# A change to a kernel

A Trainium2 kernel in raw Bass. Each change is traced through the code before it is run; then its result is given, and at the end why.

## The inputs

From the reference program:

~~~python
D_MODEL = 1024
BATCH = 1
SEQ = 1024
DEPTH = 2
N_HEADS_A = 8
HEAD_DIM_A = 64
ROT_DIM = HEAD_DIM_A // 4
ROPE_THETA = 500000.0
DILATED_BRANCHES = ((128, 1), (512, 4), (2048, 16))
N_HEADS_B = 4
DV_B = 128
DK_B = DV_B // 2
GATE_RANK = 16
GATE_TAU = 16.0
GLA_CHUNK = 64
D_SGU = D_MODEL
N_GROUPS_C = 8
GROUP_C = D_SGU // N_GROUPS_C
SGU_CHUNK = 128
D_FF = 2816
CONV_W = 3
A_WIDTH = N_HEADS_A * HEAD_DIM_A
B_QK = N_HEADS_B * DK_B
B_V = N_HEADS_B * DV_B
AB_SPLITS = (A_WIDTH, A_WIDTH, A_WIDTH, B_QK, B_QK, B_V, B_V, GATE_RANK)
W_IN_AB = 3 * A_WIDTH + 2 * B_QK + 2 * B_V + GATE_RANK
NEG = -1e30
EPS = 1e-6
kernel_name = 'hybrid_dilated_gla_sgu_convffn'
_drawn_inputs = setup_inputs
def setup_inputs(seed: int = 0) -> dict:
    key = jax.random.key(seed)
    ks = jax.random.split(key, 24)
    f32 = jnp.float32
    n_even = (DEPTH + 1) // 2
    n_odd = DEPTH // 2
    out_scale = (2 * DEPTH) ** -0.5
    def normal(k, shape, scale):
        return jax.random.normal(k, shape, f32) * scale
    def gain(k, shape):
        return 1.0 + 0.02 * jax.random.normal(k, shape, f32)
    x = normal(ks[0], (BATCH, SEQ, D_MODEL), 1.0)
    positions = (jnp.arange(SEQ, dtype=jnp.int32)[None, :]
                 + jax.random.randint(ks[1], (BATCH, 1), 0, 4096, dtype=jnp.int32))
    return {
        'x': x,
        'positions': positions,
        'norm_mix': gain(ks[2], (DEPTH, D_MODEL)),
        'norm_ffn': gain(ks[3], (DEPTH, D_MODEL)),
        'w_in_ab': normal(ks[4], (n_even, D_MODEL, W_IN_AB), D_MODEL ** -0.5),
        'w_gate_up': normal(ks[5], (n_even, GATE_RANK, B_QK), GATE_RANK ** -0.5),
        'b_gate_up': normal(ks[6], (n_even, B_QK), 0.1),
        'g_out_b': gain(ks[7], (n_even, DV_B)),
        'w_out_ab': normal(ks[8], (n_even, D_MODEL, D_MODEL), D_MODEL ** -0.5 * out_scale),
        'w_in_c': normal(ks[9], (n_odd, D_MODEL, 2 * D_SGU), D_MODEL ** -0.5),
        'g_sgu': gain(ks[10], (n_odd, D_SGU)),
        'w_spatial': normal(ks[11], (n_odd, N_GROUPS_C, SGU_CHUNK, SGU_CHUNK), SGU_CHUNK ** -0.5),
        'b_spatial': 1.0 + normal(ks[12], (n_odd, N_GROUPS_C, SGU_CHUNK), 0.05),
        'w_out_c': normal(ks[13], (n_odd, D_SGU, D_MODEL), D_SGU ** -0.5 * out_scale),
        'w_up': normal(ks[14], (DEPTH, D_MODEL, 2 * D_FF), D_MODEL ** -0.5),
        'conv_w': normal(ks[15], (DEPTH, CONV_W, 2 * D_FF), CONV_W ** -0.5),
        'conv_b': normal(ks[16], (DEPTH, 2 * D_FF), 0.01),
        'w_down': normal(ks[17], (DEPTH, D_FF, D_MODEL), D_FF ** -0.5 * out_scale),
        'norm_final': gain(ks[18], (D_MODEL,)),
    }
def setup_inputs(seed=0):
    import zlib
    import numpy as np
    out = dict(_drawn_inputs(seed))
    spreads = {}
    factors = {'norm_mix': 4.26,
     'norm_ffn': 5.096,
     'b_gate_up': 5.397,
     'g_out_b': 8.0,
     'g_sgu': 8.0,
     'b_spatial': 3.925,
     'conv_b': 8.0,
     'norm_final': 2.896}
    for name, (base, spread) in spreads.items():
        noise = np.random.default_rng([zlib.crc32(name.encode()), seed]).standard_normal(out[name].shape)
        drawn = base * np.exp(spread * noise) if base else spread * noise
        out[name] = jnp.asarray(drawn.astype(out[name].dtype))
    for name, factor in factors.items():
        out[name] = (out[name] * factor).astype(out[name].dtype)
    return out
~~~

## The kernel

This version passes the check below. Parts that the changes do not touch are left out, as marked.

~~~python
from collections import namedtuple
from contextlib import ExitStack
import numpy as np
import concourse.bass as bass
from concourse import mybir
F32 = mybir.dt.float32
F32R = mybir.dt.float32r
I32 = mybir.dt.int32
U32 = mybir.dt.uint32
ALU = mybir.AluOpType
ACT = mybir.ActivationFunctionType
P = 128
D = 1024
S = 1024
# ... lines 15 to 20 left out
NCH = S // CH
# ... lines 22 to 25 left out
EPS = 1e-6
# ... lines 27 to 63 left out
def build(nc, xT, pos, consts, logmul, gains, wgu, bgu, wgl, w_in, w_out, w_u, w_v, w_outc, wsT, bsp,
          w_up, w_dn, conv, outT):
    with ExitStack() as ctx:
# ... lines 67 to 117 left out
        b_k = [sb("b_k0", 88, [P, S]), sb("b_k1", scr[0], [P, S])]
        b_q = [sb("b_q0", 92, [P, S]), sb("b_q1", scr[1], [P, S])]
        b_cum, b_e = sb("b_cum", scr[2], [P, S]), sb("b_e", scr[3], [P, S])
# ... lines 121 to 125 left out
        b_st = sb("b_st", 144, [P, NCH, P])
        b_att = sb("b_att", 172, [P, S])
        b_v = sb("b_v", 180, [P, S])
# ... lines 129 to 178 left out
        class Bsem:
            def __init__(self):
                self.ready = sem("b_result_ready")
                self.free = sem("b_result_taken")
# ... lines 183 to 185 left out
                self.min = sem("b_min")
# ... lines 187 to 189 left out
                self.state = sem("b_state")
                self.zero = sem("b_scores_zeroed")
                self.osq = [sem("b_out0_squared"), sem("b_out1_squared")]
                self.oe = [sem("b_out0_ln_exp"), sem("b_out1_ln_exp")]
                self.o = [sem("b_out0_steps"), sem("b_out1_steps")]
        B = Bsem()
        class Asem:
            def __init__(self):
                self.half = sem("a_first_half_projected")
                self.vt = sem("a_v_transposed")
                self.free = sem("a_proj_taken")
# ... lines 201 to 268 left out
        class Csem:
            def __init__(self):
# ... lines 271 to 279 left out
                self.ready = sem("c_result_ready")
                self.free = sem("c_result_taken")
# ... lines 282 to 413 left out
        def _(pool):
            def split(parity, loaded, slot, done, *free):
                pool.wait_ge(s_wdma[parity], loaded)
                for s_free, count in free:
# ... lines 418 to 423 left out
            def plain(n, slot, *free):
                split(n % 2, 16 * (n // 2 + 1), slot, n + 2, *free)
            def looped(n0, i, per, slot, *free):
                split(n0 % 2, i * (8 * per) + 16 * (n0 // 2 + 1), slot, i * per + (n0 + 2), *free)
# ... lines 428 to 439 left out
            def ffn(F, layer, res, norm):
# ... lines 441 to 451 left out
                for p in range(1, FT):
# ... lines 453 to 474 left out
                    pool.tensor_tensor(sums[:, 1, :], a21, a22, ALU.add).then_inc(F.sum.sem, 1)
# ... lines 476 to 486 left out
                    pool.wait_ge(*past(F.draw[n % 4], 16 * (n // 4 + 1)))
                    if n < 8:
                        pool.wait_ge(*past(F.prod, products(FT - 1, (P2, P5, P3, P4)[n // 2])))
                    else:
                        pool.wait_ge(*past(F.dk, n - 7))
                    pool.tensor_tensor(down_weight(w_hi, n), down_raw(n), ones[:, 0:1].to_broadcast([P, HALF]), ALU.mult
                                       ).then_inc(F.dhi.sem, 1)
                    pool.wait_ge(*past(F.dhi, n + 1))
                    pool.tensor_tensor(down_weight(w_lo, n), down_raw(n), down_weight(w_hi, n).bitcast(F32),
                                       ALU.subtract).then_inc(F.dlo.sem, 1)
            ffn(f0, 0, R_F0, norms[1])
            for t in range(4):
                plain(N_V + t, SLOT[t], past(f0.dk, DOWN - 6 + 2 * t))
            for t in range(4):
                plain(N_V + 4 + t, SLOT[t], (C.slot, t + 1) if t < 3 else (s_proj, R_V + ST))
            for m in range(KT):
                plain(N_CU + m, CU_SLOT[m % 2], (C.slot, 4 + m) if m < 2 else (s_proj, R_CU + m - 1))
            plain(N_WOC, WOC_SLOT[0], (C.slot, 6))
            plain(N_WOC + 1, WOC_SLOT[1], (s_proj, R_CU))
            with pool.Fori(0, (KT - 2) // 2) as i:
                for t in range(2):
                    looped(N_WOC + 2 + t, i, 2, WOC_SLOT[t], (s_proj, i * 2 + (R_WOC + t + 1)))
            ffn(f1, 1, R_F1, norms[3])
        def kv_col(c):
# ... lines 511 to 522 stand in the diff
        def b_out(kind, bp, a=0):
            slot = B_SEQ[b_index(kind, bp, a)][3]
            return ps[:, 2 * slot:2 * slot + 2, :].rearrange("p b n -> p (b n)")
        def b_count(kind, bp, a=0):
            n = b_index(kind, bp, a)
            projected = sum(r[0] in PROJECTED for r in B_SEQ[:n + 1])
            return (s_proj, projected) if kind in PROJECTED else (B.ready, n + 1 - projected)
        def b_taken(n):
            kind, bp, a, _ = B_SEQ[n]
# ... lines 532 to 537 stand in the diff
        V0, V1, T0, T1, K0, Q0, K1, Q1 = range(8)
        def unit(U):
            return U // 16, U % 16 // 2, U % 2
        def groups(qt):
            return range(0, qt + 1, 4)
        def groups_before(U):
            return sum(len(groups(unit(v)[1])) for v in range(U))
        PIECES = ((5, 5, 4, 4, 4, 4, 3, 3, 3, 3, 2, 2, 2, 2, 2, 2),) * 2 + (
                  (4, 4, 4, 4, 3, 3, 3, 3, 2, 2, 2, 2, 2, 2, 1, 1), (2, 2, 2, 2) + (0,) * 12)
        WO_START = 7
        def pieces_of(U):
            hp, u = U // 16, U % 16
            target, first = (hp + 1, 0) if hp < NHP - 1 else (hp, 50 - sum(PIECES[hp]))
            first += sum(PIECES[hp][:u])
            return [(target, first + j) for j in range(PIECES[hp][u])]
        def parts_of(U):
            last = (7, 15, 16, 17, 25, 33, 41, 49)
            return [(target, last.index(j)) for target, j in pieces_of(U) if j in last]
        WO_ORDER = (4, 5, 6, 7, 0, 1, 2, 3)
        @block.tensor
        def _(pe):
            def cross(out_of, act_hi_k, act_lo_k, wh, wl, k, first, last):
                out = out_of
                ins = None
                for h in range(2):
# ... lines 563 to 594 left out
            def b_project(kind, bp, a=0):
                slot_free(kind, bp, a)
                tile = N_B + 6 * bp + {"k": 0, "q": 1, "v": 2, "r": 4}[kind] + a
                project(b_out(kind, bp, a), tile % 2, tile + 1)
            def gate(bp):
                slot_free("g", bp)
                pe.wait_ge(B.glt, 1)
                pe.wait_ge(s_tab, 16 * 6)
                for st in range(ST):
                    ins = pe.matmul(b_out("g", bp)[:, st * P:(st + 1) * P], glT[0:17, st * P:(st + 1) * P],
                                    wgu_sb[0:17, bp * P:(bp + 1) * P], start=True, stop=True)
                ins.then_inc(B.ready, 1)
            def cumulate(bp):
                slot_free("cum", bp)
                pe.wait_ge(B.la, bp + 1)
                for st in range(ST):
                    ins = pe.matmul(b_out("cum", bp)[:, st * P:(st + 1) * P], b_la[:, st, :], cst[:, C_U:C_U + P],
                                    start=True, stop=True)
                ins.then_inc(B.ready, 1)
            def kd_transposes(bp):
                slot_free("kd", bp)
                pe.wait_ge(B.dec, 6 * bp + 2)
                for st in range(ST):
                    ins = pe.transpose(b_out("kd", bp)[:, st * P:(st + 1) * P], b_kd[:, st * P:(st + 1) * P], ident)
                ins.then_inc(B.ready, 1)
            def bv_transposes(bp, h):
                slot_free("vt", bp, h)
                pe.wait_ge(*b_taken(b_index("v", bp, h)))
                for st in range(ST):
                    ins = pe.transpose(b_out("vt", bp, h)[:, st * P:(st + 1) * P], b_vt[:, h, st * P:(st + 1) * P], ident)
                ins.then_inc(B.ready, 1)
            def chunk_kv(bp, g):
                slot_free("kv", bp, g)
                pe.wait_ge(*b_taken(b_index("vt", bp, 1)))
                for c in range(4 if g < 3 else 3):
                    n = 4 * g + c
                    rows = slice(CH * (n % 2), CH * (n % 2) + CH)
                    col = kv_col(c)
                    ins = pe.matmul(b_out("kv", bp, g)[:, col:col + 256], b_kdn[rows, n // 2, :], b_vn[rows, n // 2, :],
                                    start=True, stop=True)
                ins.then_inc(B.ready, 1)
            def chunk_scores(bp):
                slot_free("att", bp, 0)
                slot_free("att", bp, 1)
                pe.wait_ge(B.dec, 6 * bp + 6)
                for st in range(ST):
                    cols = slice(st * P, (st + 1) * P)
                    for h in range(2):
                        rows = slice(64 * h, 64 * h + 64)
                        ins = pe.matmul(b_out("att", bp, h)[:, cols], b_k[bp][rows, cols], b_q[bp][rows, cols],
                                        start=True, stop=True)
                        if st == ST - 1:
                            ins.then_inc(B.ready, 1)
            def chunk_out(bp):
                slot_free("o", bp, 0)
                slot_free("o", bp, 1)
                pe.wait_ge(B.state, 31 * bp + 31)
                pe.wait_ge(*b_taken(b_index("att", bp, 1)))
                for st in range(ST):
# ... lines 654 to 657 left out
                    for n in (2 * st, 2 * st + 1):
                        for h in range(2):
                            rows = slice(64 * h, 64 * h + 64)
                            ins = pe.matmul(b_out("o", bp, h)[:, n * CH:(n + 1) * CH], b_st[rows, n, :],
                                            b_qe[rows, n * CH:(n + 1) * CH], start=False, stop=True, skip_group_check=True)
                            if n == NCH - 1:
                                ins.then_inc(B.ready, 1)
            def out_squares(bp, h):
                slot_free("ss", bp, h)
                pe.wait_ge(B.osq[h], bp + 1)
                t = b_v if h == 0 else b_att
                for c in range(2):
                    ins = pe.matmul(b_out("ss", bp, h)[:, c * HALF:(c + 1) * HALF], ones[:], t[:, c * HALF:(c + 1) * HALF],
                                    start=True, stop=True)
                ins.then_inc(B.ready, 1)
            pe.wait_ge(s_wgl, 1)
            for k in range(KT + 1):
                if k < KT:
                    pe.wait_ge(*past(norms[0].lo, k + 1))
                    ins = cross(ps[0:16, 2:4, :].rearrange("p b n -> p (b n)"), act_hi[:, k, :], act_lo[:, k, :],
                                wgl_hi[:, k, :], wgl_lo[:, k, :], k, k == 0, k == KT - 1)
                    if k == KT - 1:
                        ins.then_inc(B.gl, 1)
                if k == 1:
                    pe.wait_ge(s_wsplit, N_B + 1)
                if k >= 1:
                    wcols = slice((k - 1) * P, k * P)
                    ins = cross(b_out("k", 0), act_hi[:, k - 1, :], act_lo[:, k - 1, :], w_hi[:, 0, wcols],
                                w_lo[:, 0, wcols], k - 1, k == 1, k == KT)
            ins.then_inc(s_proj, 1)
            pe.wait_ge(s_setup, 1)
            sum_squares(norms[0], slot2(2))
            b_project("q", 0)
            pe.wait_ge(*past(norms[0].var, 1))
            b_project("v", 0, 0)
            gate(0)
            b_project("v", 0, 1)
            cumulate(0)
            b_project("r", 0, 0)
            kd_transposes(0)
# ... lines 698 to 713 stand in the diff
            kd_transposes(1)
            bv_transposes(1, 0)
            bv_transposes(1, 1)
            b_project("r", 1, 1)
            def half_tile(hp, t, h, bank, k):
                n = N_A + 3 * hp + t
                if k == 0:
                    pe.wait_ge(s_wsplit, n + 1)
                out, cols, wcols = ps[:, bank, :], slice(h * HALF, (h + 1) * HALF), slice(k * P, (k + 1) * P)
                pe.matmul(out, w_hi[:, n % 2, wcols], act_hi[:, k, cols], start=(k == 0), stop=False)
                pe.matmul(out, w_hi[:, n % 2, wcols], act_lo[:, k, cols], start=False, stop=False)
                ins = pe.matmul(out, w_lo[:, n % 2, wcols], act_hi[:, k, cols], start=False, stop=(k == KT - 1))
                if k == KT - 1:
                    ins.then_inc(A.half if h == 0 else s_proj, 1)
            def v_transposes(hp, h):
                pe.wait_ge(A.free, 6 * hp + 1 + h)
                for st in range(4 * h, 4 * h + 4):
                    ins = pe.transpose(ps[:, h, (st % 4) * P:(st % 4 + 1) * P], a_vt[:, st * P:(st + 1) * P], ident)
                ins.then_inc(A.vt, 1)
            def piece(hp, j):
                if j < 16:
                    part, k = j // 8, j % 8
                elif j < 18:
                    part, k = T0 + j - 16, 0
                else:
                    part, k = K0 + (j - 18) // 8, (j - 18) % 8
                if part == V0 or part == V1:
                    if k == 0 and hp:
                        pe.wait_ge(A.free, 6 * hp - 1 + part)
# ... lines 743 to 749 left out
                else:
                    if k == 0:
                        pe.wait_ge(A.free, 6 * hp + 3 + part - K1)
# ... lines 753 to 811 left out
            for g in range(3):
                chunk_kv(1, g)
            pe.wait_ge(*b_taken(b_index("kd", 1)))
            for j in range(8):
                piece(0, j)
            chunk_kv(1, 3)
# ... lines 818 to 858 left out
            def residual(O, base, first):
                for m in range(first, KT):
                    if m >= 4:
                        pe.wait_ge(O.added, m - 3)
                    elif O is WOC:
                        pe.wait_ge(C.free, 13 + m)
# ... lines 865 to 1026 left out
            def c_u(r, m):
                if r >= 4:
                    pe.wait_ge(C.free, r - 3)
# ... lines 1030 to 1036 left out
            for g in range(KT):
                r = 2 + g
                if r >= 4:
                    pe.wait_ge(C.free, r - 3)
                for n in range(ST):
                    ins = pe.matmul(slot2(r)[:, n * P:(n + 1) * P], vs[:, g, n, :], wst[:, g, :], start=True, stop=True)
                ins.then_inc(C.ready, 1)
# ... lines 1044 to 1048 left out
        def _(dve):
            def carry_wait(j):
                dve.memset(carry[:, j:j + 1], 0.0)
            def norm_var(norm, psum):
                dve.wait_ge(*past(norm.sum, 1))
                dve.tensor_scalar(sq[:, 0, :], psum, 1.0 / D, EPS, ALU.mult, ALU.add).then_inc(norm.var.sem, 1)
            def norm_refine(norm):
# ... lines 1056 to 1061 left out
                dve.scalar_tensor_tensor(rstd[:], v, 1.5, rstd[:], ALU.add, ALU.mult).then_inc(norm.rstd.sem, 1)
            def accumulate(norm, k):
# ... lines 1064 to 1068 left out
                dve.tensor_tensor(acc[:], acc[:], sq[:, k % 2, :], ALU.add).then_inc(norm.acc.sem, 1)
# ... lines 1070 to 1090 left out
            def angles():
# ... lines 1092 to 1094 left out
                step(dve.tensor_scalar(r_n[:], r_a[:], 1.0 / TWO_PI, MAGIC, ALU.mult, ALU.add))
                step(dve.tensor_scalar(r_n[:], r_n[:], -MAGIC, None, ALU.add))
            def reduce_angles():
                for part in PI_PARTS:
                    step(dve.scalar_tensor_tensor(r_a[:], r_n[:], -part, r_a[:], ALU.mult, ALU.add))
                step(dve.tensor_scalar(r_a[:], r_a[:], 3.1415925, -3.1415925, ALU.min, ALU.max))
            def rope_tables():
                dve.wait_ge(s_rope_a, 2)
                step(dve.scalar_tensor_tensor(ropeC[:], r_r[:], -2.0, r_r[:], ALU.mult, ALU.mult))
                step(dve.scalar_tensor_tensor(ropeC[:], ropeC[:], 1.0, rstd[:], ALU.add, ALU.mult))
                step(dve.scalar_tensor_tensor(ropeS[:], ropeS[:], cst[:, C_SGN:C_SGN + 1], rstd[:], ALU.mult, ALU.mult))
            def ready(kind, bp, a=0):
                dve.wait_ge(*b_count(kind, bp, a))
                return b_out(kind, bp, a)
            def chunks(t):
                return t.rearrange("p (n c) -> p n c", c=CH)
            def at(t, c):
                return chunks(t)[:, :, c:c + 1].to_broadcast([P, NCH, CH])
            def take_kq(kind, bp):
                out = (b_k if kind == "k" else b_q)[bp]
                dve.tensor_tensor(out[:], ready(kind, bp), rstd[:], ALU.mult).then_inc(B.free, 1)
            def take_bv(bp, h):
                if bp:
                    dve.wait_ge(*b_count("vt", bp - 1, 1))
                dve.tensor_tensor(b_vt[:, h, :], ready("v", bp, h), rstd[:], ALU.mult).then_inc(B.free, 1)
            def log_sigmoid(bp):
                g = ready("g", bp)
                dve.tensor_scalar(b_cum[:], g, 0.0, None, ALU.min).then_inc(B.min, 1)
                dve.wait_ge(B.min, bp + 1)
                dve.scalar_tensor_tensor(b_e[:], b_cum[:], 2.0, g, ALU.mult, ALU.subtract).then_inc(B.free, 1)
            def log_decay(bp):
                dve.wait_ge(B.e, 6 * bp + 2)
                dve.tensor_tensor(b_la[:].rearrange("p a b -> p (a b)"), b_cum[:], b_e[:], ALU.subtract).then_inc(B.la, 1)
            def decays(bp):
                dve.tensor_copy(b_cum[:], ready("cum", bp)).then_inc(B.free, 1)
                dve.wait_ge(*b_taken(b_index("cum", bp)))
                dve.tensor_tensor(chunks(b_e[:]), at(b_cum[:], CH - 1), chunks(b_cum[:]), ALU.subtract).then_inc(B.dec, 1)
                dve.wait_ge(B.e, 6 * bp + 3)
                dve.tensor_tensor(b_kd[:], b_k[bp][:], b_e[:], ALU.mult).then_inc(B.dec, 1)
                dve.wait_ge(B.dec, 6 * bp + 2)
# ... lines 1135 to 1140 stand in the diff
                dve.tensor_tensor(oT[:, 4 + 2 * bp + h, :], ready("r", bp, h), rstd[:], ALU.mult).then_inc(B.free, 1)
            def take_by_position(bp):
                dve.tensor_copy(b_kdn[:].rearrange("p a b -> p (a b)"), ready("kd", bp)).then_inc(B.free, 1)
                for h in range(2):
                    dve.tensor_copy(b_vn[:, :, h * P:(h + 1) * P], ready("vt", bp, h).rearrange("p (a b) -> p a b", b=P)
                                    ).then_inc(B.free, 1)
            def scan(bp, g):
                if g == 0:
                    dve.memset(b_st[:, 0, :], 0.0).then_inc(B.state, 1)
# ... lines 1150 to 1158 stand in the diff
            def zero_scores(bp):
                dve.wait_ge(B.state, 31 * bp + 31)
                dve.memset(b_att[:], 0.0).then_inc(B.zero, 1)
                dve.memset(b_cum[:], 0.0).then_inc(B.zero, 1)
                dve.wait_ge(B.zero, 2 * bp + 2)
            def mask_scores(bp, h):
                out, att = ready("att", bp, h), b_att if h == 0 else b_cum
                for c in range(ST):
                    ins = dve.copy_predicated(att[:, c * P:(c + 1) * P], cst[:, C_M64:C_M64 + P].bitcast(U32),
                                              out[:, c * P:(c + 1) * P])
                ins.then_inc(B.free, 1)
# ... lines 1170 to 1189 stand in the diff
                else:
                    dve.wait_ge(B.silu, 2 * bp + h + 1)
                    r = oT[:, 4 + 2 * bp + h, :]
                    dve.tensor_tensor(r, o[:], r, ALU.mult).then_inc(B.o[h], 1)
            take_kq("k", 0)
            take_kq("q", 0)
            take_bv(0, 0)
            log_sigmoid(0)
# ... lines 1198 to 1230 stand in the diff
                cols = slice(h * HALF, (h + 1) * HALF)
                if h == 0:
                    dve.wait_ge(A.half, 3 * hp + 1)
                    if hp:
                        dve.wait_ge(A.vn, 2 * hp)
                else:
                    dve.wait_ge(s_proj, R_A + 3 * hp + 1)
                dve.tensor_tensor(a_vt[:, cols], ps[:, h, :], rstd[:, cols], ALU.mult).then_inc(A.free, 1)
            def rope(hp, is_q, h, stage):
                cols, n = slice(h * HALF, (h + 1) * HALF), 4 * hp + 2 * h + is_q
                psum = ps[:, is_q, :]
                hi, lo = ((a_qh[hp % 2], a_ql[hp % 2]) if is_q else (a_kh[hp % 2], a_kl[hp]))
                sh, out = a_sh[hp > 0][:, 0:HALF], a_sh[hp > 0][:, HALF:S]
                if stage == 0:
                    if h == 0:
                        dve.wait_ge(A.half, 3 * hp + 2 + is_q)
                    else:
                        dve.wait_ge(s_proj, R_A + 3 * hp + 2 + is_q)
                    if n:
                        dve.wait_ge(A.rope, 5 * n)
                    dve.stream_shuffle(sh, psum, [(j + 8) % 16 if j < 16 else j for j in range(32)]).then_inc(A.rope, 1)
                    dve.tensor_tensor(out, psum, ropeC[:, cols], ALU.mult).then_inc(A.free, 1)
                    dve.wait_ge(A.rope, 5 * n + 1)
                    dve.tensor_tensor(sh, sh, ropeS[:, cols], ALU.mult).then_inc(A.rope, 1)
                    return
                dve.wait_ge(A.free, 6 * hp + 3 + 2 * h + is_q)
                dve.wait_ge(A.rope, 5 * n + 2)
                dve.tensor_tensor(out, out, sh, ALU.add).then_inc(A.rope, 1)
# ... lines 1259 to 1262 left out
            def top(U):
# ... lines 1264 to 1269 left out
                dve.tensor_tensor_reduce(a_s[:, U % 3, 0:keys], slot2(1 + U % 2)[:, 0:keys], lmul[:, S - keys:S],
                                         -A_SCALE, 1e30, ALU.add, ALU.min, tiny[:, 8 + U % 4:9 + U % 4]).then_inc(A.max, 1)
# ... lines 1272 to 1297 left out
            for g in range(3):
                scan(1, g)
            take_part(0, V0)
            scan(1, 3)
# ... lines 1302 to 1315 left out
            for U in range(UNITS):
# ... lines 1317 to 1321 left out
                if U < 5:
                    for n in (2 * U, 2 * U + 1):
                        out_step(1, 1 - n // 5, n % 5)
# ... lines 1325 to 1337 left out
            def residual(O, res, norm, F, layer):
# ... lines 1339 to 1360 left out
                for m in range(KT):
# ... lines 1362 to 1364 left out
                    dve.tensor_tensor(x[:, m, :], x[:, m, :], slot2(m), ALU.add).then_inc(O.added, 1)
# ... lines 1366 to 1384 left out
            def ffn(F, layer, norm, nxt, last):
# ... lines 1386 to 1388 left out
                def taps(p, t):
# ... lines 1390 to 1392 left out
                    dve.scalar_tensor_tensor(fc[:, 1:S], fz[:, t, 0:S - 1], cw[:, layer, tile, 1:2], fc[:, 1:S],
                                             ALU.mult, ALU.add).then_inc(F.tap.sem, 1)
                    dve.wait_ge(*past(F.tap, 2 * tile + 1))
                    dve.scalar_tensor_tensor(fc[:, 2:S], fz[:, t, 0:S - 2], cw[:, layer, tile, 0:1], fc[:, 2:S],
                                             ALU.mult, ALU.add).then_inc(F.tap.sem, 1)
                def gate(p):
                    dve.wait_ge(*past(F.tap, 4 * p + 4))
                    dve.wait_ge(*past(F.silu, p + 1))
                    if p >= 2:
                        dve.wait_ge(*past(F.kept[p % 2], 16 * (p // 2)))
                    elif p == 0:
                        for m in range(4, 6):
                            dve.wait_ge(s_x[m], 48 + 32 * layer)
                    dve.tensor_tensor(gst[:, p % 2, :], fs[:], slot2(3), ALU.mult).then_inc(F.gated.sem, 1)
# ... lines 1407 to 1412 left out
                def pair(p):
                    dve.wait_ge(*past(F.prod, products(p, P2)))
                    dve.wait_ge(*past(F.snap, 3 * p - 2))
                    dve.tensor_tensor(fz[:, 0, 0:HALF], ps[:, 3, :], snap[:, 0, :], ALU.add).then_inc(F.ev.sem, 1)
                    gate(p - 1)
# ... lines 1418 to 1421 left out
                    dve.tensor_tensor(fz[:, 1, HALF:S], ps[:, p % 2, :], snap[:, 2, :], ALU.add).then_inc(F.ev.sem, 1)
# ... lines 1423 to 1427 left out
                    dve.tensor_tensor(fz[:, 0, HALF:S], ps[:, 2, :], snap[:, 1, :], ALU.add).then_inc(F.ev.sem, 1)
# ... lines 1429 to 1436 left out
                def add(m):
# ... lines 1438 to 1441 left out
                    dve.tensor_tensor(x[:, m, :], x[:, m, :], slot2(m), ALU.add).then_inc(F.xadd.sem, 1)
# ... lines 1443 to 1449 left out
                gate(FT - 1)
                for n in range(3, DOWN):
                    g_low(n)
                    if n == FT + 4:
                        for m in range(4):
                            add(m)
# ... lines 1456 to 1461 left out
                for m in range(4, KT):
                    add(m)
# ... lines 1464 to 1475 left out
            dve.tensor_tensor(v8, sums[:, 0:8], sums[:, 8:16], ALU.add).then_inc(C.t, 1)
            dve.wait_ge(C.t, 1)
            dve.tensor_scalar(v8, v8, 1.0 / D, EPS, ALU.mult, ALU.add).then_inc(C.t, 1)
# ... lines 1479 to 1483 left out
            dve.scalar_tensor_tensor(y8, t8, 1.5, y8, ALU.add, ALU.mult).then_inc(C.t, 1)
# ... lines 1485 to 1487 left out
            def c_scale(r, m):
# ... lines 1489 to 1491 left out
                dve.tensor_tensor(cz[:, m % 2, :], slot2(r), rstd[:], ALU.mult).then_inc(C.free, 1)
# ... lines 1493 to 1498 left out
            for g in range(KT):
                r = 2 + g
                dve.wait_ge(C.ready, g + 1)
                dve.scalar_tensor_tensor(vs[:, g, :, :], slot2(r).rearrange("p (a b) -> p a b", b=P),
                                         gain[:, G_SGU + g:G_SGU + g + 1],
                                         bspb[:, None, g * P:(g + 1) * P].to_broadcast([P, ST, P]),
                                         ALU.mult, ALU.add).then_inc(C.free, 1)
            dve.wait_ge(C.free, 10)
# ... lines 1507 to 1518 left out
            def last_add(h, m):
                cols = LAST[h]
                dve.wait_ge(*past(f1.dres, 3 + 4 * h + m - 3))
                dve.tensor_tensor(x[:, m, cols], x[:, m, cols], slot2(m)[:, cols], ALU.add).then_inc(L[h].added, 1)
            def last_accumulate(h, m):
# ... lines 1524 to 1526 left out
                dve.tensor_tensor(acc[:, cols], acc[:, cols], sq[:, m % 2, cols], ALU.add).then_inc(L[h].acc, 1)
            def last_var(h):
                dve.wait_ge(L[h].sum, 1)
                dve.tensor_scalar(sq[:, 0, LAST[h]], ps[:, h, :], 1.0 / D, EPS, ALU.mult, ALU.add).then_inc(L[h].step, 1)
            def last_refine(h):
# ... lines 1532 to 1537 left out
                dve.scalar_tensor_tensor(y, v, 1.5, y, ALU.add, ALU.mult).then_inc(L[h].step, 1)
# ... lines 1539 to 1553 left out
                        last_scale(0, range(3))
                    elif h and m == 6:
                        last_scale(0, range(3, 5))
                last_accumulate(h, KT - 1)
            last_var(1)
            last_scale(0, range(5, KT))
            last_refine(1)
            last_scale(1, range(KT))
        @block.scalar
        def _(act):
            def guess(norm):
                act.wait_ge(*past(norm.var, 1))
                act.activation(rstd[:], sq[:, 0, :], ACT.Ln).then_inc(norm.ln.sem, 1)
                act.wait_ge(*past(norm.ln, 1))
                act.activation(rstd[:], rstd[:], ACT.Exp, scale=-0.5).then_inc(norm.exp.sem, 1)
            def high(norm, k):
                act.activation(act_hi[:, k, :], x[:, k, :], ACT.Copy, scale=gain[:, norm.col + k:norm.col + k + 1]
                               ).then_inc(norm.hi.sem, 1)
            def square(norm, k):
                if k >= 3:
                    act.wait_ge(*past(norm.acc, k - 2))
                act.activation(sq[:, k % 2, :] if k else acc[:], x[:, k, :], ACT.Square).then_inc(norm.sq.sem, 1)
            act.wait_ge(s_cst, 16)
            for k in range(KT):
                act.wait_ge(s_x[k], 16)
# ... lines 1579 to 1589 stand in the diff
                act.activation(b_v[:], b_e[:], ACT.Exp).then_inc(B.e, 1)
                act.wait_ge(B.e, 6 * bp + 4)
                act.activation(b_e[:], b_e[:], ACT.Exp, scale=-1.0).then_inc(B.e, 1)
                act.activation(b_cum[:], b_cum[:], ACT.Exp).then_inc(B.e, 1)
            def b_silu(bp, h):
                act.wait_ge(*b_taken(b_index("r", bp, h)))
                r = oT[:, 4 + 2 * bp + h, :]
                act.activation(r, r, ACT.Silu).then_inc(B.silu, 1)
            def b_square(bp, h):
                act.wait_ge(*b_taken(b_index("o", bp, h)))
                act.activation((b_v if h == 0 else b_att)[:], (b_k if h == 0 else b_q)[bp][:], ACT.Square
                               ).then_inc(B.osq[h], 1)
# ... lines 1602 to 1610 stand in the diff
            b_square(0, 0)
            b_square(0, 1)
# ... lines 1613 to 1620 stand in the diff
            def take_vn(hp, h):
                act.wait_ge(A.vt, 2 * hp + h + 1)
                if hp >= 2:
                    act.wait_ge(A.pv, 16 * (hp - 1))
                act.activation(a_vn[hp % 2][:, 4 * h:4 * h + 4, :].rearrange("p a b -> p (a b)"), ps[:, h, :], ACT.Copy
                               ).then_inc(A.vn, 1)
            def exp(U):
                keys = (unit(U)[1] + 1) * P
                act.wait_ge(A.max, U + 1)
                if U >= 4:
                    act.wait_ge(A.rl, U - 3)
                act.activation(a_s[:, U % 3, 0:keys], a_s[:, U % 3, 0:keys], ACT.Exp, scale=-1.0,
                               bias=tiny[:, 8 + U % 4:9 + U % 4], accum_out=tiny[:, 12 + U % 4:13 + U % 4]
                               ).then_inc(A.e, 1)
            def take(U, gi):
                n = min(4, unit(U)[1] + 1 - 4 * gi)
                act.wait_ge(A.pt, groups_before(U) + gi + 1)
                if U >= 2:
                    act.wait_ge(A.pv, U - 1)
                act.activation(a_pt[:, U % 2, 4 * gi * P:(4 * gi + n) * P], ps[:, 6, 0:n * P], ACT.Copy).then_inc(A.ptf, 1)
            def split_high(O, k):
                src = oT[:, k, :] if O is WO else vs[:, k, :, :].rearrange("p a b -> p (a b)")
                act.activation(act_hi[:, k, :], src, ACT.Copy).then_inc(O.hi, 1)
            take_vn(0, 0)
            take_vn(0, 1)
            b_square(1, 0)
# ... lines 1647 to 1654 stand in the diff
                    take(U, gi)
                if U + 2 < UNITS:
                    exp(U + 2)
                for target, part in parts_of(U):
                    if part == T0 or part == T1:
                        take_vn(target, part - T0)
                kk = U - 16 * (NHP - 1) - WO_START + 2
                if 0 <= kk < KT - 1:
                    if kk == 0:
                        act.wait_ge(s_proj, R_WO)
                        act.wait_ge(B.o[0], 10)
                        act.wait_ge(B.o[1], 10)
                    if WO_ORDER[kk] == NHP - 2:
                        act.wait_ge(A.of, 8 * (NHP - 1))
                    split_high(WO, WO_ORDER[kk])
            act.wait_ge(A.of, UNITS // 2)
            split_high(WO, NHP - 1)
            for k in range(KT):
                act.dma_start(x[:, k, :], xT[k]).then_inc(s_x[k], 16)
            def residual(O, res, norm, F, layer):
                def gain_x(out, j, k):
                    act.wait_ge(*past(F.tadd, 4 * j))
                    act.activation(out[:], x[:, k, :], ACT.Copy, scale=gain[:, norm.col + k:norm.col + k + 1]
                                   ).then_inc(F.xg.sem, 1)
# ... lines 1679 to 1813 left out
            act.activation(tiny[:, 52:60], tiny[:, 44:52], ACT.Ln).then_inc(C.ta, 1)
            act.wait_ge(C.ta, 1)
            act.activation(tiny[:, 52:60], tiny[:, 52:60], ACT.Exp, scale=-0.5).then_inc(C.ta, 1)
            for m in range(KT - 1):
                act.wait_ge(C.free, m + 1 if m < 2 else 8 + m + 1)
# ... lines 1819 to 1823 left out
            act.wait_ge(C.free, 8 + KT)
# ... lines 1825 to 1830 left out
            def last_guess(h):
                y = rstd[:, LAST[h]]
                act.wait_ge(L[h].step, 1)
                act.activation(y, sq[:, 0, LAST[h]], ACT.Ln).then_inc(L[h].guess, 1)
# ... lines 1835 to 1894 left out
~~~

## The check

Each version is built for the chip and then run in the instruction-level simulator with its race detector on. The run must end, and the outputs must be finite and agree with the reference within bounds. A version can fail by a data race, a semaphore race, a deadlock, NaN or inf, wrong values, a read of memory that it has not written, or a refusal by the build. The simulator fills memory that was never written with NaN and refuses most reads of bytes that still belong to an earlier tile. The race detector takes semaphore waits and drains, with what follows from them, as order. Queue order serves between TensorE's matmuls and transposes, except in the row-tile case below; on another engine it does not order a compute instruction's write after an earlier compute instruction's read, whatever the distance. It also counts as data races, when nothing orders them, two engines on one PSUM bank and 32-partition quadrant, reads included; two matmuls from different row tiles of one tiling mode into one bank and quadrant; and two Pool instructions in which different Q7 cores both read or both write the same 16 partitions, the cores being counted from each operand's start partition. A wait on an engine's compute instruction covers its earlier compute instructions. Most reads of SBUF or PSUM bytes last written under another tensor's name are refused, padding included.

## Change 1, to the kernel above

~~~diff
--- before.py
+++ after.py
@@ -511,12 +511,12 @@
             return (c % 2) * HALF + (c // 2) * 256
         B_SEQ = (("k", 0, 0, 0), ("q", 0, 0, 3), ("v", 0, 0, 2), ("g", 0, 0, 1), ("v", 0, 1, 0), ("cum", 0, 0, 3),
                  ("r", 0, 0, 2), ("kd", 0, 0, 1), ("vt", 0, 0, 0), ("vt", 0, 1, 3), ("r", 0, 1, 2),
-                 ("kv", 0, 0, 1), ("kv", 0, 1, 0), ("kv", 0, 2, 3), ("kv", 0, 3, 2), ("att", 0, 0, 1), ("att", 0, 1, 0),
-                 ("k", 1, 0, 3), ("o", 0, 0, 2), ("o", 0, 1, 1), ("q", 1, 0, 0), ("ss", 0, 0, 3), ("ss", 0, 1, 2),
-                 ("v", 1, 0, 1), ("g", 1, 0, 0), ("v", 1, 1, 3), ("cum", 1, 0, 2), ("r", 1, 0, 1), ("kd", 1, 0, 0),
-                 ("vt", 1, 0, 3), ("vt", 1, 1, 2), ("r", 1, 1, 1),
-                 ("kv", 1, 0, 3), ("kv", 1, 1, 2), ("kv", 1, 2, 1), ("kv", 1, 3, 3), ("att", 1, 0, 2), ("att", 1, 1, 1),
-                 ("o", 1, 0, 3), ("o", 1, 1, 2), ("ss", 1, 0, 1), ("ss", 1, 1, 3))
+                 ("kv", 0, 0, 1), ("kv", 0, 1, 0), ("kv", 0, 2, 3), ("k", 1, 0, 2), ("kv", 0, 3, 1), ("att", 0, 0, 0),
+                 ("att", 0, 1, 3), ("q", 1, 0, 1), ("o", 0, 0, 2), ("o", 0, 1, 0), ("v", 1, 0, 1), ("g", 1, 0, 0),
+                 ("ss", 0, 0, 3), ("ss", 0, 1, 2), ("v", 1, 1, 1), ("cum", 1, 0, 2), ("r", 1, 0, 3), ("kd", 1, 0, 0),
+                 ("vt", 1, 0, 1), ("vt", 1, 1, 2), ("r", 1, 1, 3),
+                 ("kv", 1, 0, 1), ("kv", 1, 1, 2), ("kv", 1, 2, 3), ("kv", 1, 3, 1), ("att", 1, 0, 2), ("att", 1, 1, 3),
+                 ("o", 1, 0, 1), ("o", 1, 1, 2), ("ss", 1, 0, 3), ("ss", 1, 1, 1))
         PROJECTED = ("k", "q", "v", "r")
         def b_index(kind, bp, a=0):
             return [r[:3] for r in B_SEQ].index((kind, bp, a))
@@ -532,6 +532,8 @@
             if kind == "kv":
                 return B.state, 31 * bp + min(8 * (a + 1) + 1, 31)
             return B.free, sum(r[0] != "kv" for r in B_SEQ[:n + 1])
+        def out_variance(h):
+            return b_st[:, 0:8, :].rearrange("p a b -> p (a b)") if h == 0 else b_v[:]
         def out_guess(bp, h):
             return b_kd if h == 0 else (b_qe, glT)[bp]
         UNITS = 16 * NHP
@@ -698,16 +700,17 @@
             bv_transposes(0, 0)
             bv_transposes(0, 1)
             b_project("r", 0, 1)
-            for g in range(4):
+            for g in range(3):
                 chunk_kv(0, g)
+            b_project("k", 1)
+            chunk_kv(0, 3)
             chunk_scores(0)
-            b_project("k", 1)
+            b_project("q", 1)
             chunk_out(0)
-            b_project("q", 1)
+            b_project("v", 1, 0)
+            gate(1)
             out_squares(0, 0)
             out_squares(0, 1)
-            b_project("v", 1, 0)
-            gate(1)
             b_project("v", 1, 1)
             cumulate(1)
             b_project("r", 1, 0)
@@ -1135,6 +1138,7 @@
                 dve.tensor_tensor(chunks(b_e[:]), chunks(b_cum[:]), at(b_cum[:], CH // 2 - 1), ALU.subtract).then_inc(B.dec, 1)
                 dve.wait_ge(B.e, 6 * bp + 6)
                 dve.scalar_tensor_tensor(b_qe[:], b_q[bp][:], A_SCALE, b_cum[:], ALU.mult, ALU.mult).then_inc(B.dec, 1)
+                take_gate(bp, 0)
                 dve.scalar_tensor_tensor(b_q[bp][:], b_q[bp][:], A_SCALE, b_v[:], ALU.mult, ALU.mult).then_inc(B.dec, 1)
                 dve.tensor_tensor(b_k[bp][:], b_k[bp][:], b_e[:], ALU.mult).then_inc(B.dec, 1)
             def take_gate(bp, h):
@@ -1150,9 +1154,9 @@
                 kv = ready("kv", bp, g)
                 for c in range(4 if g < 3 else 3):
                     n = 4 * g + c
-                    dve.wait_ge(B.state, 31 * bp + 2 * n + 1)
                     for h in range(2):
                         rows = slice(64 * h, 64 * h + 64)
+                        dve.wait_ge(B.state, 31 * bp + (2 * n + h if n else 1))
                         dve.scalar_tensor_tensor(
                             b_st[rows, n + 1, :], b_st[rows, n, :], b_cum[rows, n * CH + CH - 1:(n + 1) * CH],
                             kv[rows, kv_col(c) + h * P:kv_col(c) + (h + 1) * P], ALU.mult, ALU.add).then_inc(B.state, 1)
@@ -1170,20 +1174,20 @@
             def take_bo(bp, h):
                 dve.tensor_copy((b_k if h == 0 else b_q)[bp][:], ready("o", bp, h)).then_inc(B.free, 1)
             def out_var(bp, h):
-                v = b_e if h == 0 else b_v
-                dve.tensor_scalar(v[:], ready("ss", bp, h), 1.0 / P, EPS, ALU.mult, ALU.add).then_inc(B.free, 1)
+                v = out_variance(h)
+                dve.tensor_scalar(v, ready("ss", bp, h), 1.0 / P, EPS, ALU.mult, ALU.add).then_inc(B.free, 1)
             def out_step(bp, h, step):
-                v, y, o = b_e if h == 0 else b_v, out_guess(bp, h), (b_k if h == 0 else b_q)[bp]
+                v, y, o = out_variance(h), out_guess(bp, h), (b_k if h == 0 else b_q)[bp]
                 c0 = 5 * bp
                 if step == 0:
                     dve.wait_ge(B.oe[h], 2 * bp + 2)
-                    dve.scalar_tensor_tensor(v[:], v[:], -0.5, y[:], ALU.mult, ALU.mult).then_inc(B.o[h], 1)
+                    dve.scalar_tensor_tensor(v, v, -0.5, y[:], ALU.mult, ALU.mult).then_inc(B.o[h], 1)
                     return
                 dve.wait_ge(B.o[h], c0 + step)
                 if step == 1:
-                    dve.tensor_tensor(v[:], v[:], y[:], ALU.mult).then_inc(B.o[h], 1)
+                    dve.tensor_tensor(v, v, y[:], ALU.mult).then_inc(B.o[h], 1)
                 elif step == 2:
-                    dve.scalar_tensor_tensor(y[:], v[:], 1.5, y[:], ALU.add, ALU.mult).then_inc(B.o[h], 1)
+                    dve.scalar_tensor_tensor(y[:], v, 1.5, y[:], ALU.add, ALU.mult).then_inc(B.o[h], 1)
                 elif step == 3:
                     dve.wait_ge(B.osq[h], bp + 1)
                     dve.scalar_tensor_tensor(o[:], o[:], gain[:, G_OUT:G_OUT + 1], y[:], ALU.mult, ALU.mult).then_inc(B.o[h], 1)
@@ -1198,33 +1202,32 @@
             log_decay(0)
             take_bv(0, 1)
             decays(0)
-            take_gate(0, 0)
             take_by_position(0)
             take_gate(0, 1)
-            for g in range(4):
+            for g in range(3):
                 scan(0, g)
+            take_kq("k", 1)
+            scan(0, 3)
             zero_scores(0)
             mask_scores(0, 0)
             mask_scores(0, 1)
             angles()
-            take_kq("k", 1)
+            take_kq("q", 1)
             take_bo(0, 0)
             take_bo(0, 1)
             reduce_angles()
-            take_kq("q", 1)
+            take_bv(1, 0)
+            log_sigmoid(1)
             out_var(0, 0)
             out_var(0, 1)
+            log_decay(1)
             for step_n in range(5):
                 out_step(0, 0, step_n)
-            rope_tables()
-            take_bv(1, 0)
-            log_sigmoid(1)
             for step_n in range(5):
                 out_step(0, 1, step_n)
-            log_decay(1)
+            rope_tables()
             take_bv(1, 1)
             decays(1)
-            take_gate(1, 0)
             take_by_position(1)
             take_gate(1, 1)
             def take_v(hp, h):
@@ -1579,11 +1582,12 @@
                 high(norms[0], k)
                 square(norms[0], k)
             guess(norms[0])
-            def b_exps(bp):
+            def b_gate_exps(bp):
                 act.wait_ge(*b_taken(b_index("g", bp)))
                 act.activation(b_e[:], b_e[:], ACT.Exp).then_inc(B.e, 1)
                 act.wait_ge(B.e, 6 * bp + 1)
                 act.activation(b_e[:], b_e[:], ACT.Ln, bias=1.0).then_inc(B.e, 1)
+            def b_exps(bp):
                 act.wait_ge(B.dec, 6 * bp + 1)
                 act.activation(b_e[:], b_e[:], ACT.Exp).then_inc(B.e, 1)
                 act.wait_ge(B.dec, 6 * bp + 3)
@@ -1602,9 +1606,12 @@
             def b_guess(bp, h):
                 act.wait_ge(*b_taken(b_index("ss", bp, h)))
                 y = out_guess(bp, h)
-                act.activation(y[:], (b_e if h == 0 else b_v)[:], ACT.Ln).then_inc(B.oe[h], 1)
+                act.activation(y[:], out_variance(h), ACT.Ln).then_inc(B.oe[h], 1)
+            def b_root(bp, h):
+                y = out_guess(bp, h)
                 act.wait_ge(B.oe[h], 2 * bp + 1)
                 act.activation(y[:], y[:], ACT.Exp, scale=-0.5).then_inc(B.oe[h], 1)
+            b_gate_exps(0)
             b_exps(0)
             b_silu(0, 0)
             b_silu(0, 1)
@@ -1613,8 +1620,11 @@
             act.wait_ge(s_rope_v, 10)
             act.activation(ropeS[:], r_a[:], ACT.Sin).then_inc(s_rope_a, 1)
             act.activation(r_r[:], r_a[:], ACT.Sin, scale=0.5).then_inc(s_rope_a, 1)
+            b_gate_exps(1)
             b_guess(0, 0)
             b_guess(0, 1)
+            b_root(0, 0)
+            b_root(0, 1)
             b_exps(1)
             b_silu(1, 0)
             b_silu(1, 1)
@@ -1647,8 +1657,10 @@
             b_square(1, 1)
             exp(0)
             b_guess(1, 1)
+            b_root(1, 1)
             exp(1)
             b_guess(1, 0)
+            b_root(1, 0)
             for U in range(UNITS):
                 hp, u = U // 16, U % 16
                 for gi in range(len(groups(unit(U)[1]))):
~~~

### Trace

1. Hunks in order.
- B_SEQ: new order and PSUM slots from index 14 on. In the second head pair, slots 1 and 3 trade places.
- out_variance: h 0 uses `b_st[:, 0:8, :]`, h 1 uses `b_v`.
- PE: `k1` goes before `chunk_kv(0, 3)`, `q1` before `chunk_out(0)`, `v(1,0)` and `gate(1)` before the squares.
- decays: `take_gate(bp, 0)` moves inside.
- scan: one wait per half on B.state.
- out_var and out_step use out_variance.
- DVE main order is changed to match.
- ACT: b_exps is split into b_gate_exps and b_exps, b_guess into b_guess and b_root, and their calls are reordered.

2. Does B_SEQ agree with PE issue order? The new list runs 11 kv0 s1, 12 kv1 s0, 13 kv2 s3, 14 k1 s2, 15 kv3 s1, 16 att0 s0, 17 att1 s3, 18 q1 s1, 19 o0 s2, 20 o1 s0, 21 v10 s1, 22 g1 s0, 23 ss0 s3, 24 ss1 s2, 25 v11 s1, 26 cum1 s2, 27 r10 s3, 28 kd1 s0, 29 vt10 s1, 30 vt11 s2, 31 r11 s3. The PE calls follow this order. The s_proj order is still k, q, v, v, r, r, then k1, q1, v10, v11, r10, r11, so the weight-tile waits keep their meaning. B.ready follows kv0..kv3, att0, att1, o0, o1, g1, ss0, ss1, cum1, and `gate(1)` does stand before `out_squares(0, 0)`.

3. Do the DVE increments of B.free follow the same order? DVE takes k1, runs scan 3, then takes att0, att1, q1, o0, o1, v10, g1 (second instruction of log_sigmoid), ss0, ss1, v11, cum1. Then r10 is taken inside decays, followed by kd1, vt10, vt11, r11. This is B_SEQ with the kv entries removed. For pair 0, cum, r00, kd, vt, vt, r01 match indices 5 to 10. Every `b_taken` count therefore names the intended instruction.

4. Slot handover and deadlock. k1 on s2 needs r01 taken, which happens before scan 0. kv3 on s1 needs kv0, state 9. att0 on s0 needs state 17, att1 on s3 needs 25. q1 on s1 needs kv3, state 31. o0 needs k1, and o1 needs att0. v10 needs q1, g1 needs o1, ss0 needs att1, ss1 needs o0. Each predecessor is taken earlier in DVE order than the product that waits for it. The body of slot_free is not printed. No cycle appears: ACT `b_gate_exps(1)` needs g1 taken, DVE log_decay(1) then needs B.e 8, and ACT reaches that before it waits for ss.

5. Can `take_gate(bp, 0)` in decays hang? It waits for r00 on s_proj. PE issues r00 before `kd_transposes`, and its slot needs only v00 taken. For pair 1, r10 on s3 needs ss0 taken, which is earlier. The move puts one disjoint write to oT between the b_qe read and the b_q write. The dec increments keep their numbers: b_qe 4, b_q 5, b_k 6, the count chunk_scores waits for.

6. scan counts. The memset gives 1. Chunk n, half h brings the semaphore to 2n+2+h. Its input `b_st[rows, n, :]` was written at 2(n-1)+2+h = 2n+h. n=0 waits 1, n=1 waits 2 and 3, n=7 waits 14 and 15, n=14 waits 28 and 29. Each is exactly its own half's predecessor. The final count is still 31. In each half both SBUF inputs start at the same partition, 0 or 64, so the quadrant hazard of the Trainium skill's VectorE page does not arise.

7. b_st as variance, pair 0. The shape is 8*128 = 1024 = S, contiguous. out_var(0,0) waits for ss0 on B.ready, and PE's ss matmul follows the chunk_out reads of b_st, so those reads are over. DVE's own scan reads are covered by the state 31 wait in zero_scores. ACT Ln reads after `b_taken(ss)`. out_step 0 waits oe 2 before it overwrites. Step 2 is the last reader, and step 3 waits `B.o[h]` 3, which covers it. scan(1,0)'s memset of `b_st[:, 0, :]` comes after. For the name check, the bytes are written under b_st before being read.

8. b_e and b_cum, written early by log_sigmoid(1). b_e's last readers are decays(0)'s b_k product (DVE) and ACT's third to fifth exps. zero_scores waits `B.state` and `B.zero`, which cover the first, and the DVE waits on B.e cover the others. b_cum holds h 1 scores, read by chunk_out. take_bo(0,1) waits for o1 on B.ready, increments at n == NCH-1, so these reads are done. out_var no longer touches b_e, so ss0 cannot destroy the gate values that log_decay(1) still needs.

9. B.e and oe counts. b_exps(0) ends at 6. b_gate_exps(1) gives 7 and 8, its inner wait is 7, and log_decay(1) waits 8. b_exps(1) waits dec 7, then 9, and its inner wait is B.e 10. oe: Ln gives 2bp+1, b_root waits for it and gives 2bp+2. Both Lns of pair 0 precede both Exps, each on its own oe semaphore.

10. b_v: ACT squares write it after o is taken, PE reads it for ss0, and out_var(0,1) overwrites it after ss1 is ready, which covers ss0. ACT's exp into b_v in b_exps(1) waits dec 9, issued by DVE after all h 1 steps of pair 0. b_kd and b_qe as guesses: decays(1) rewrites them after step 3, and step 4's wait on B.o 4 covers that read.

11. b_vt, k1 and q1. take_bv(1,0) waits vt(0,1), so PE has finished with b_vt. k1 goes into scr[0], which the old order already wrote between angles and reduce_angles. q1 into scr[1] now precedes reduce_angles, which reads r_n and r_a. v10 and log_sigmoid(1) now precede rope_tables, which reads r_r. Could those rope scratches share bytes with b_q1, b_vt or b_cum? The allocation lines are left out. The printed lines show no shared address.

12. rope semaphores: angles and reduce_angles keep their order and step counts, ACT still waits 10, and rope_tables waits s_rope_a 2. ACT reaches both Sins before b_gate_exps(1), and they need nothing DVE issues later.

13. Pair 1. Products 32 to 41 use s1, s2, s3, s1, s2, s3, s1, s2, s3, s1. Slot 0 is last used by kd1, and `pe.wait_ge(*b_taken(b_index("kd", 1)))` guards banks 0 and 1 before piece(0, 0). Attention scores use `slot2(1 + U % 2)` and pt uses bank 6. Slot 1's last B product is now ss(1,1) and slot 3's is ss(1,0), formerly reversed. The PE wait before the first scores is left out, so whether it names one or both squares cannot be settled here.

14. b_st in pair 1 holds h 0 variance until out_step(1, 0, 2), n = 7, U = 3. Formerly it died at chunk_out(1). Whether an attention buffer lies at 144 KiB is likewise left out. b_v is as before, and root and guess are adjacent for pair 1, as before.

15. Weighing. Every printed order, count and handover closes. The riskiest new access is the variance in b_st: for pair 0 it is closed by the ss ready wait and by `dve.wait_ge(B.o[h], c0 + step)`. What remains is unseen: the wait before the first attention scores in slot 1, and addresses that may overlap the lengthened lives. A failure there would most likely show as a data race. The forecast is a pass, with moderate confidence.

Verdict before the run: it passes the check (chance of passing: 66 in 100).

### Result

The version passed the check. It also gave the right result on a Trainium2 chip.

## Why change 1 passed

A near version failed with a data race:

~~~text
RaceCondition: Single-core race (core 0)
WRITE(b_e_99) without proper synchronization with prior op READ(b_e_99) which is Activation instruction #31, but this WRITE is only synchronized with Activation instructions through #28.
Prior Instruction I-17352 : ACT Activation wait:S[b_result_taken]>=19 out=[dt.float32@b_kd_100_set:[[1024, 128], [1, 1024]]] in=[dt.float32@b_e_99_set:[[1024, 128], [1, 1024]], 0, 1, 0] func=ActivationFunctionType.Ln  update:S[b_out0_ln_exp]++1
[cut]
~~~

From that version to this one (the hunks that bear on the fault; 5 others are left out):

~~~diff
--- before.py
+++ after.py
@@ -533,4 +533,6 @@
                 return B.state, 31 * bp + min(8 * (a + 1) + 1, 31)
             return B.free, sum(r[0] != "kv" for r in B_SEQ[:n + 1])
+        def out_variance(h):
+            return b_st[:, 0:8, :].rearrange("p a b -> p (a b)") if h == 0 else b_v[:]
         def out_guess(bp, h):
             return b_kd if h == 0 else (b_qe, glT)[bp]
@@ -1173,18 +1175,18 @@
                 dve.tensor_copy((b_k if h == 0 else b_q)[bp][:], ready("o", bp, h)).then_inc(B.free, 1)
             def out_var(bp, h):
-                v = b_e if h == 0 else b_v
-                dve.tensor_scalar(v[:], ready("ss", bp, h), 1.0 / P, EPS, ALU.mult, ALU.add).then_inc(B.free, 1)
+                v = out_variance(h)
+                dve.tensor_scalar(v, ready("ss", bp, h), 1.0 / P, EPS, ALU.mult, ALU.add).then_inc(B.free, 1)
             def out_step(bp, h, step):
-                v, y, o = b_e if h == 0 else b_v, out_guess(bp, h), (b_k if h == 0 else b_q)[bp]
+                v, y, o = out_variance(h), out_guess(bp, h), (b_k if h == 0 else b_q)[bp]
                 c0 = 5 * bp
                 if step == 0:
                     dve.wait_ge(B.oe[h], 2 * bp + 2)
-                    dve.scalar_tensor_tensor(v[:], v[:], -0.5, y[:], ALU.mult, ALU.mult).then_inc(B.o[h], 1)
+                    dve.scalar_tensor_tensor(v, v, -0.5, y[:], ALU.mult, ALU.mult).then_inc(B.o[h], 1)
                     return
                 dve.wait_ge(B.o[h], c0 + step)
                 if step == 1:
-                    dve.tensor_tensor(v[:], v[:], y[:], ALU.mult).then_inc(B.o[h], 1)
+                    dve.tensor_tensor(v, v, y[:], ALU.mult).then_inc(B.o[h], 1)
                 elif step == 2:
-                    dve.scalar_tensor_tensor(y[:], v[:], 1.5, y[:], ALU.add, ALU.mult).then_inc(B.o[h], 1)
+                    dve.scalar_tensor_tensor(y[:], v, 1.5, y[:], ALU.add, ALU.mult).then_inc(B.o[h], 1)
                 elif step == 3:
                     dve.wait_ge(B.osq[h], bp + 1)
@@ -1216,11 +1218,10 @@
             reduce_angles()
             take_bv(1, 0)
+            log_sigmoid(1)
             out_var(0, 0)
             out_var(0, 1)
-            log_sigmoid(1)
-            for step_n in range(4):
+            log_decay(1)
+            for step_n in range(5):
                 out_step(0, 0, step_n)
-            log_decay(1)
-            out_step(0, 0, 4)
             for step_n in range(5):
                 out_step(0, 1, step_n)
@@ -1605,7 +1607,10 @@
                 act.wait_ge(*b_taken(b_index("ss", bp, h)))
                 y = out_guess(bp, h)
-                act.activation(y[:], (b_e if h == 0 else b_v)[:], ACT.Ln).then_inc(B.oe[h], 1)
+                act.activation(y[:], out_variance(h), ACT.Ln).then_inc(B.oe[h], 1)
+            def b_root(bp, h):
+                y = out_guess(bp, h)
                 act.wait_ge(B.oe[h], 2 * bp + 1)
                 act.activation(y[:], y[:], ACT.Exp, scale=-0.5).then_inc(B.oe[h], 1)
+            b_gate_exps(0)
             b_exps(0)
             b_silu(0, 0)
~~~

The easiest place to break is `b_e` while pair 1's gate work starts before pair 0's output normalisation ends. In the near version `out_var(0, 0)` put the variance in `b_e`, ACT's `Ln` read it, and `log_sigmoid(1)` followed both `out_var` calls with nothing that waited for that `Ln`.

The message fits. The prior read is an `Ln` from `b_e` into `b_kd` with `S[b_result_taken]>=19`, and ss(0,0) is the 19th non-kv product in that order. The write is only covered through Activation #28, while the read is #31. The writing instruction is not named. It is likely `log_sigmoid(1)`'s `scalar_tensor_tensor(b_e[:], ...)`.

Here `out_variance(0)` returns `b_st[:, 0:8, :]`, so neither `out_var` nor that `Ln` touches `b_e`. The early `log_sigmoid(1)` write then meets only pair 0's decay reads, covered by `dve.wait_ge(B.e, 6 * bp + 6)` and the later B.state wait. In the starting kernel the `Ln` did read `b_e`, but `out_step(0, 0, 0)` waited `B.oe[h]` 2 before `log_sigmoid(1)` ran.

`b_st` is free by then: ss(0,0) is ready only after the `chunk_out(0)` matmuls. The deciding rule, from the check, is that only semaphore waits and drains, with what follows from them, order two engines.

The trace in hindsight. The forecast was right. Step 8 decided it: `out_var` no longer touches `b_e`, and pair 0's earlier readers of `b_e` are waited for. Step 7 closes the new use of `b_st`.

One false step, harmless. Step 1 says "In the second head pair, slots 1 and 3 trade places". That holds from v(1,1) on where 1 or 3 was used, but k(1) went from 3 to 2, q(1) from 0 to 1, and v(1,0) stayed on 1.

Step 4 rested on the unprinted body of `slot_free`, step 11 on unprinted addresses, step 13 on the unprinted wait before the first scores, and step 14 on what else lies in `b_st`'s bytes. The pass shows no fault there in the simulator, and the chip run gave the right result.

To carry over. When the next round's first write to a scratch buffer moves earlier, list the other engine's last read of that buffer and find the wait that covers it, or confirm that the read now goes to another buffer that is already free.
